# A change to a kernel

A Trainium2 kernel in raw Bass. Each change is traced through the code before it is run; then its result is given, and at the end why.

## The inputs

From the reference program:

~~~python
D_MODEL = 1024
BATCH = 1
SEQ = 512
DEPTH = 1
SSM_GROUP = 16
SSM_WIDTH = D_MODEL // 2
SSM_GROUPS = SSM_WIDTH // SSM_GROUP
SSM_STATE = 64
CONV_WIDTH = D_MODEL
CONV_K = 3
D_FF = 4 * D_MODEL
NORM_EPS = 1e-6
DT_MIN = 1e-3
DT_MAX = 1e-1
SPLIT_SIZES = (SSM_WIDTH, CONV_WIDTH, CONV_WIDTH, CONV_WIDTH, D_MODEL, D_MODEL)
IN_COLS = sum(SPLIT_SIZES)
SPLIT_POINTS = tuple(int(v) for v in np.cumsum(SPLIT_SIZES)[:-1])
CTX_LEN = 256
GRID_W = 64
MIX_W = D_MODEL
F_W = MIX_W // 2
F_GROUPS = 4
F_GROUP_W = F_W // F_GROUPS
DN_W = MIX_W - F_W
DN_HEADS = 4
DK = DN_W // DN_HEADS
DV = DN_W // DN_HEADS
QK_W = DN_HEADS * DK
V_W = DN_HEADS * DV
CONV_CH = 2 * QK_W + V_W
W_IN = F_W + CONV_CH + V_W + 4 * DN_HEADS
CHUNK = 64
N_GROUPS = 4
EXPERTS_PER_GROUP = 8
N_EXPERTS = N_GROUPS * EXPERTS_PER_GROUP
TOP_K = 2
D_EXPERT = D_MODEL // 2
MOE_BLOCK = 128
EPS = 1e-6
_drawn_inputs = setup_inputs
def setup_inputs(seed=0):
    out = dict(first_inputs(seed))
    for name, value in second_inputs(seed + 1).items():
        if name != "x":
            out[name + "_2"] = value
    return out
def setup_inputs(seed=0):
    import zlib
    import numpy as np
    out = dict(_drawn_inputs(seed))
    spreads = {}
    factors = {'lam_re': 64.0,
     'lam_im': 30.208,
     'log_dt': 28.752,
     'ssm_b_re': 39.779,
     'ssm_b_im': 31.544,
     'ssm_c_re': 38.712,
     'ssm_c_im': 40.552,
     'conv_b': 4.546,
     'norm_mlp_g': 2.725,
     'ctx_2': 5.347,
     'c_ctx_2': 8.0,
     'b_mod_2': 4.131,
     'norm1_g_2': 7.313,
     'onorm_g_2': 8.0,
     'norm2_g_2': 4.418,
     'b_group_2': 8.0,
     'b_router_2': 25.938,
     'final_g_2': 8.456}
    for name, (base, spread) in spreads.items():
        noise = np.random.default_rng([zlib.crc32(name.encode()), seed]).standard_normal(out[name].shape)
        drawn = base * np.exp(spread * noise) if base else spread * noise
        out[name] = __import__('jax').numpy.asarray(drawn.astype(out[name].dtype))
    for name, factor in factors.items():
        out[name] = (out[name] * factor).astype(out[name].dtype)
    return out
~~~

## The kernel

This version passes the check below. Parts that the changes do not touch are left out, as marked.

~~~python
from contextlib import ExitStack
import concourse.bass as bass
import numpy as np
from concourse import mybir
F32 = mybir.dt.float32
I32 = mybir.dt.int32
ALU = mybir.AluOpType
ACT = mybir.ActivationFunctionType
AXX = mybir.AxisListType.X
P = 128
D = 1024
T = 512
TC = 256
# ... lines 14 to 21 left out
H = 4
# ... lines 23 to 45 left out
ZPIECES = 12
ZROWS = XROWS // ZPIECES
# ... lines 48 to 80 left out
def dense_plan():
# ... lines 82 to 122 left out
    unit("iz", "DDDD")
# ... lines 124 to 145 left out
NPAIR = 6
BATCH = 3
FILL = {(0, 0): (("ktok", 4), ("vtok", 4)), (0, 1): (("ktok", 5), ("vtok", 5)), (1, 0): (("ktok", 0),),
        (1, 1): (("vtok", 0),), (1, 2): (("ktok", 3),), (1, 3): (("vtok", 3),), (2, 0): (("ktok", 1),),
# ... lines 150 to 158 stand in the diff
    return [(n, s, j) for n in names for s in range(2)]
def delta_counts():
# ... lines 161 to 171 stand in the diff
        inv, i = j < NPAIR, j - 1
        old, lat, more, begun = i >= 0, i >= 2, 0 <= i < NPAIR - 1, i >= 1
        fill = [list(FILL.get((j, n), ())) for n in range(4)]
        merge = lambda n: both((n,), j) if inv else []
        pe += merge("X1") + fill[0]
        pe += [("ks", 0, i)] * begun + [("UA", 0, j)] * inv + [("ks", 1, i)] * begun + [("UA", 1, j)] * inv + fill[1]
        pe += both(("qs",), i) * lat + merge("X2") + fill[2]
        pe += both(("v",), i) * old + merge("U2") + fill[3]
        pe += both(("su",), i) * more + both(("o",), i) * lat
        pe += [("kq", 3, 1), ("kq", 0, 1)] * (j == 2)
        act += merge("X1") + fill[0] + merge("UA") + fill[1]
        act += [("KD", 0, i)] * more + merge("X2") + [("KD", 1, i)] * more + fill[2] + merge("U2") + fill[3]
        if j == BATCH:
            dve += both(("TR",), 3) + both(("TR",), 4) + both(("TR",), 5) + both(("AT",), 5)
# ... lines 186 to 192 stand in the diff
class Count:
    def __init__(self, sem):
        self.sem, self.n = sem, 0
# ... lines 196 to 199 left out
def program(nc, a, out):
    units = dense_plan()
    names = [u for u, _ in units if u[0] != "-"]
    first_group, total = {}, 0
# ... lines 204 to 206 left out
        first_group[name] = total
# ... lines 208 to 217 left out
    with ExitStack() as ctx:
# ... lines 219 to 221 left out
        def sem(name):
            if name not in sems:
                sems[name] = ctx.enter_context(nc.semaphore(name))
            return sems[name]
        K1 = 256
        arena = sb("arena", [P, 193 * K1])
        def at(kib, kib_n):
            return arena[:, int(kib * K1):int((kib + kib_n) * K1)]
# ... lines 230 to 282 left out
        zT = at(152, 8).rearrange("p (h t) -> p h t", h=H)
# ... lines 284 to 288 left out
        sqq = at(96, 8).rearrange("p (h t) -> p h t", h=H)
        U_full = lambda s, i: at(16 + 2 * (3 * s + i % BATCH), 2)
        A_blocks = lambda s, i: at(3 * s + i % BATCH, 1).rearrange("p (h c) -> p h c", h=H)
# ... lines 292 to 300 stand in the diff
        Y = at(42, 4).rearrange("p (i j) -> p i j", i=32)
        Y_TERM = at(46, 1)
        batch_rows = lambda s, i: slice(64 * s + 16 * (i % BATCH), 64 * s + 16 * (i % BATCH) + 16)
# ... lines 304 to 308 left out
        tbuf = at(116, 4).rearrange("p (b t) -> p b t", b=2)
# ... lines 310 to 317 left out
        N_PE, N_ACT, N_DVE, N_POOL = delta_counts()
        V4 = lambda x: x.rearrange("p (h i) -> p h i", h=H)
        S = at(164, 4).rearrange("p (d h e) -> p d h e", d=2, h=H)
# ... lines 321 to 342 left out
        xs = nc.dram_tensor("expert_rows", [XROWS, D], F32, kind="Internal").ap()
        scr = nc.dram_tensor("blocks_out", [24, 4 * SCR_BLOCK], F32, kind="Internal").ap()
        inv = nc.dram_tensor("block_inverses", [96, 1024], F32, kind="Internal").ap()
        shift_rows = nc.dram_tensor("shift_rows", [2 * D], F32, kind="Internal").ap()
        decay = nc.dram_tensor("decay_rows", [48, P], F32, kind="Internal").ap()
# ... lines 348 to 350 left out
        zero = sb("zero", [P, 512])
# ... lines 352 to 420 left out
        def load_unit(eng, name):
            dst, src = unit_view(name)
            eng.dma_start(dst, src).then_inc(sem(f"unit_loaded{slot_of(name)}"), 16)
# ... lines 424 to 442 left out
        def evacuated(eng, g):
            e, n = groups[g]
            eng.wait_ge(sem({"A": "act_evac", "D": "dve_evac"}[e]), n + 1)
        def unit_evacuated(eng, name):
            evacuated(eng, last_group[name] - 1)
        def sp_rows(sp):
# ... lines 449 to 459 left out
            for dst, src in row_loads:
                sp.dma_start(dst, src).then_inc(sem("rows_loaded"), 16)
# ... lines 462 to 513 left out
        def pe_seven(pe, name):
# ... lines 515 to 519 left out
            for m in VISITS:
# ... lines 521 to 532 left out
                bank, nk = seven_bank(name, m), l.shape[1]
# ... lines 534 to 603 left out
        def dve_first(dve, name, between=lambda n: None):
            c11, c12, c21, c22 = (hidden_quarter(name, c) for c in ("11", "12", "21", "22"))
            bank_free(dve, name, "M1")
            for step, (m, dst, x, rows_of_mod) in enumerate((
# ... lines 608 to 610 left out
                nc.vector.tensor_tensor(dst, x, in_two(seven_bank(name, m)), ALU.add).then_inc(sem("seven_dve"), 1)
# ... lines 612 to 653 left out
        def pe_turn(pe, src, nk, tag, first=0):
# ... lines 655 to 661 left out
        def act_turned(act, dst, nk, tag, scale, bias=None, first=0):
# ... lines 663 to 674 left out
        def pe_unit_T(pe, name, src, kn, cols=range(4), width=T):
# ... lines 676 to 679 left out
        def pe_unit_R(pe, name, src, kn, width=512):
# ... lines 681 to 684 left out
        BETA, G, GCUM, EG, NEG, KDEC, ETOT = range(7)
# ... lines 686 to 710 left out
        def dve_mod(dve, ch, do, bank):
            STT, TT = nc.vector.scalar_tensor_tensor, nc.vector.tensor_tensor
            g = first_group["-mc"]
            ps = bank(g)
            mcf = mc[:].rearrange("p a b -> p (a b)")
            for i in range(2):
                ins = TT(mcf[:, 16 * i:16 * i + 16], ps[:, 16 * i:16 * i + 16], c1[:, 2, 16:32], ALU.add)
                if i:
                    ins.then_inc(sem("dve_evac"), 1)
# ... lines 720 to 726 left out
            for i in range(8):
                ps = bank(g + i)
                v = modb[:, 512 * i:512 * i + 512]
                TT(v, ps[:], v, ALU.add).then_inc(sem("dve_evac"), 1)
# ... lines 731 to 734 left out
        def pe_second(pe):
# ... lines 736 to 752 left out
            for name in ("ik", "iv", "iq", "iz", "if"):
                loaded(pe, name)
                g0 = first_group[name]
                for i in range(last_group[name] - g0):
                    src, w = (xT, T) if i < 4 else (hcT, TC)
# ... lines 758 to 766 stand in the diff
                        nc.tensor.matmul(PB[4][:, 24 * d:24 * d + 24], C[("up", "lo")[d]],
                                         gk[:, G, d].rearrange("p c h -> p (c h)"), start=True, stop=True)
                    nc.tensor.matmul(PB[4][:, 48:96], ones, gk[:, G].rearrange("p d c h -> p (d c h)"), start=True,
# ... lines 770 to 781 stand in the diff
                evacuated(pe, g0 + n - 4)
                for c in range(4):
                    l = nc.tensor.matmul(PB[(g0 + n) % 4][:, P * c:P * c + P], fT[:, c, HALF * r + P * k:HALF * r + P * k + P],
                                         C["dft"][:, P * r:P * r + P], start=True, stop=True)
                l.then_inc(sem("group_done"), 1)
            evacuated(pe, g0)
            for c in range(4):
# ... lines 789 to 796 stand in the diff
            for q in range(4):
                b = PB[(g0 + q) % 4]
                evacuated(pe, g0 + q - 4)
                f = slice(P * q, P * q + P)
                for k in range(2):
                    nc.tensor.matmul(b[:, 0:HALF + 1], fy[:, k, 0, f], W["dft"][:, k, 0:HALF + 1], start=(k == 0), stop=False)
                nc.tensor.matmul(b[:, 0:HALF + 1], f_mid[0:1, f], W["dft"][0:1, 2, 0:HALF + 1], start=False, stop=True)
# ... lines 804 to 811 stand in the diff
            mix = [mixF[:, c] for c in range(4)] + [zT[:, c] for c in range(4)]
            def mixed_half(k, h, lo, hi):
                for c in range(lo, hi):
# ... lines 815 to 818 left out
            taken = [S_BANK["o", s, NPAIR - 1] for s in range(2)]
# ... lines 820 to 822 left out
            pe.wait_ge(sem("delta_update"), N_DVE["o", 1, NPAIR - 1])
# ... lines 824 to 866 left out
            both = rt(10).rearrange("p k e -> p (k e)")
            nc.tensor.matmul(PB[g % 4][:, 0:P], C["up_s"], both, start=True, stop=True)
            nc.tensor.matmul(PB[g % 4][:, P:2 * P], ones, both, start=True, stop=True).then_inc(sem("group_done"), 1)
# ... lines 870 to 876 left out
        MERGE_BANK = lambda s, n: PB[2 * s][:, 0:128] if n == "X1" else PB[2 * s][:, 256:512] if n == "U2" else (
# ... lines 878 to 884 left out
        def side_free(pe, u):
            n = S_PE.index(u)
            if u == ("kk", 0, 0):
                pe.wait_ge(sem("delta_evac"), N_ACT["decay"])
            if u == ("kk", 3, 0):
                pe.wait_ge(sem("delta_update"), N_DVE["sums"])
            if n >= 4:
                last = S_PE[n - 4]
                if last == "qnorms":
                    pe.wait_ge(sem("delta_update"), N_DVE["qsums"])
                elif last[0] == "kk":
                    pe.wait_ge(sem("delta_update"), N_DVE[("MU",) + KK_LAST[last]])
                elif last[0] == "kq":
                    pe.wait_ge(sem("delta_update"), N_DVE[("AT",) + KQ_LAST[last]])
                elif last[0] in ("ktok", "vtok"):
                    pe.wait_ge(sem("delta_evac"), N_ACT[last])
                else:
                    read = {"ks": "R", "qs": "QS", "v": "VN", "su": "S", "o": "oq" if last[2] >= 4 else "o"}[last[0]]
                    pe.wait_ge(sem("delta_update"), N_DVE[(read,) + last[1:]])
# ... lines 904 to 911 left out
        def pe_keys(pe, c, batch):
            side_free(pe, ("kk", c, batch))
            heads_product(S_BANK["kk", c, batch], keys(c), keys(c)).then_inc(sem("delta_product"), 1)
        def pe_queries(pe, c, n):
            side_free(pe, ("kq", c, n))
            heads_product(S_BANK["kq", c, n], keys(c), queries(c)).then_inc(sem("delta_product"), 1)
        def pe_delta_first(pe):
            pe.wait_ge(sem("gdiff"), 1)
            nc.tensor.transpose(PB[4][0:48, 0:P], gk[:, GCUM].rearrange("p d c h -> p (d c h)"), ident).then_inc(
                sem("delta_product"), 1)
# ... lines 922 to 926 left out
            l.then_inc(sem("delta_product"), 1)
            for c in KK_IN[0][0]:
                pe_keys(pe, c, 0)
        def pe_query_norms(pe):
# ... lines 931 to 935 left out
                    l = nc.tensor.matmul(S_BANK["qnorms"][:, n:n + 1], sqq[:, h, c * P:(c + 1) * P], ones[:, 0:1], start=True,
                                         stop=True)
            l.then_inc(sem("delta_product"), 1)
        def pe_delta(pe):
            m = half_of
            def turns(j, place):
                for kind, c in FILL.get((j, place), ()):
                    side_free(pe, (kind, c))
                    heads_turn(S_BANK[kind, c], keys(c) if kind == "ktok" else values(c)).then_inc(sem("delta_product"), 1)
            for j in range(NPAIR + 1):
                i = j - 1
                inv, old, lat, more, begun = j < NPAIR, i >= 0, i >= 2, 0 <= i < NPAIR - 1, i >= 1
                rows = lambda b: slice(32 * b, 32 * b + 32)
                def cross1(s):
                    mu, bank = V4(MU(s, j)), MERGE_BANK(s, "X1")
                    pe.wait_ge(sem("delta_update"), N_DVE["TR", s, j])
                    if j:
                        pe.wait_ge(sem("delta_evac"), N_ACT["U2", s, j - 1])
# ... lines 954 to 958 left out
                    l.then_inc(sem("delta_product"), 1)
                def merge1(s):
                    u, bank = U_blocks(s, j), MERGE_BANK(s, "UA")
                    pe.wait_ge(sem("delta_evac"), N_ACT["X1", s, j])
                    if j:
                        pe.wait_ge(sem("delta_evac"), N_ACT["UA", s, j - 1])
# ... lines 965 to 972 left out
                    l.then_inc(sem("delta_product"), 1)
                def cross2(s):
                    mu, bank = V4(MU(s, j)), MERGE_BANK(s, "X2")
                    x, y = slice(64 * s, 64 * s + 64), slice(64 - 64 * s, 128 - 64 * s)
                    pe.wait_ge(sem("delta_evac"), N_ACT["UA", s, j])
                    if j:
                        pe.wait_ge(sem("delta_evac"), N_ACT["X2", s, j - 1])
# ... lines 980 to 982 left out
                    l.then_inc(sem("delta_product"), 1)
                def merge2(s):
                    bank = MERGE_BANK(s, "U2")
                    x, y = slice(64 * s, 64 * s + 64), slice(64 - 64 * s, 128 - 64 * s)
                    pe.wait_ge(sem("delta_evac"), N_ACT["X2", s, j])
# ... lines 988 to 990 left out
                    l.then_inc(sem("delta_product"), 1)
                def old_state(s):
                    side_free(pe, ("ks", s, i))
                    pe.wait_ge(sem("delta_update"), N_DVE["S", s, i - 1])
                    heads_product(S_BANK["ks", s, i], keys(CHUNKS[s][i]), lambda h: S[:, s, h]).then_inc(sem("delta_product"), 1)
                def asked_state(s):
                    side_free(pe, ("qs", s, i))
                    heads_product(S_BANK["qs", s, i], queries(CHUNKS[s][i]), lambda h: S[:, s, h]).then_inc(
                        sem("delta_product"), 1)
                def new_values(s):
                    side_free(pe, ("v", s, i))
                    pe.wait_ge(sem("delta_evac"), N_ACT["U2", s, i])
                    if begun:
                        pe.wait_ge(sem("delta_update"), N_DVE["R", s, i])
                        heads_product(S_BANK["v", s, i], m(U_full(s, i)), m(R_(s, i))).then_inc(sem("delta_product"), 1)
                    else:
                        c = CHUNKS[s][i]
                        pe.wait_ge(sem("delta_evac"), N_ACT["vtok", c])
                        heads_product(S_BANK["v", s, i], m(U_full(s, i)), lambda h: vtok[:, c, h]).then_inc(sem("delta_product"), 1)
                def into_state(s):
                    side_free(pe, ("su", s, i))
                    pe.wait_ge(sem("delta_update"), N_DVE["VN", s, i])
                    pe.wait_ge(sem("delta_evac"), N_ACT["KD", s, i])
                    heads_product(S_BANK["su", s, i], m(KD_[s]), m(VN[s])).then_inc(sem("delta_product"), 1)
                def outputs(s):
                    side_free(pe, ("o", s, i))
                    pe.wait_ge(sem("delta_update"), N_DVE["VN", s, i])
                    pe.wait_ge(sem("delta_update"), N_DVE["AT", s, i])
                    heads_product(S_BANK["o", s, i], m(att(s, i)), m(VN[s])).then_inc(sem("delta_product"), 1)
# ... lines 1020 to 1049 left out
                if j == 2:
                    pe_queries(pe, 3, 1)
                    pe_queries(pe, 0, 1)
        def act_second(act, group):
            def tanh(n):
# ... lines 1055 to 1057 left out
                nc.scalar.activation(tbuf[:, n % 2, 0:w], cbuf[:, n % 2, 0:w], ACT.Tanh, scale=0.5).then_inc(
                    sem("taps_tanh"), 1)
            def raw_in(n):
# ... lines 1061 to 1066 left out
                if i < 4:
                    dst, src = raw[:, n % 2, 1:9, 1:65], PB[g % 4][:].rearrange("p (y x) -> p y x", y=8)
                else:
                    dst, src = rawc[:, n % 2, 1:257], PB[g % 4][:, 0:TC]
                nc.scalar.activation(dst, src, ACT.Copy).then_inc(sem("act_evac"), 1)
# ... lines 1072 to 1097 left out
            nc.scalar.activation(gk[:, ETOT], gk[:, ETOT], ACT.Exp).then_inc(sem("gexp"), 1)
            act.wait_ge(sem("group_done"), last_group["iv"])
            act.wait_ge(sem("qkv_ready"), 20)
            for i in range(H):
# ... lines 1102 to 1123 stand in the diff
                act.wait_ge(sem("group_done"), g + 1)
                dst, src = (fy[:, i // 2, i % 2], PB[g % 4][:]) if i < 4 else (f_mid[0:1], PB[g % 4][0:1])
                nc.scalar.activation(dst, src, ACT.Copy).then_inc(sem("act_evac"), 1)
            for q in range(4):
# ... lines 1128 to 1136 left out
        def act_decay(act, s, i):
            act.wait_ge(sem("row_loaded"), 16 * 2 * BATCH * (i // BATCH + 1))
            if i == 0 and s == 0:
                act.wait_ge(sem("gdiff"), 1)
            e = V4(E(s, i))
            for h in range(H):
                nc.scalar.activation(e[:, h], e[:, h], ACT.Relu, scale=-1.0,
                                     bias=gk[:, GCUM, s, CHUNKS[s][i], h:h + 1]).then_inc(sem("decay_relu"), 1)
            act.wait_ge(sem("decay_relu"), 4 * (2 * i + s) + 4)
            nc.scalar.activation(E(s, i), E(s, i), ACT.Exp, scale=-1.0).then_inc(sem("delta_evac"), 1)
        def act_delta_first(act):
            act.wait_ge(sem("delta_product"), N_PE["decay"])
            nc.scalar.activation(grow, PB[4][0:48, 0:P], ACT.Copy).then_inc(sem("delta_evac"), 1)
        def act_key_root(act):
            act.wait_ge(sem("delta_update"), N_DVE["sums"])
            nc.scalar.activation(kroot, ksum[:, 0:24], ACT.Sqrt, scale=0.25).then_inc(sem("delta_evac"), 1)
        def act_delta(act):
            rows = lambda b: slice(32 * b, 32 * b + 32)
            def turned(j, place):
                for u in FILL.get((j, place), ()):
                    kind, c = u
                    act.wait_ge(sem("delta_product"), N_PE[u])
                    if kind == "ktok":
                        nc.scalar.activation(ktok[:, c].rearrange("p h d -> p (h d)"), S_BANK[u][:], ACT.Copy).then_inc(
                            sem("delta_evac"), 1)
                    else:
                        if c == 4:
                            act.wait_ge(sem("delta_evac"), N_ACT["root"])
# ... lines 1165 to 1167 left out
                        l.then_inc(sem("delta_evac"), 1)
            for j in range(NPAIR + 1):
                i = j - 1
                inv, more = j < NPAIR, 0 <= i < NPAIR - 1
                if inv:
                    for s in range(2):
                        y = PAIRS[s][s][1]
                        act.wait_ge(sem("delta_update"), N_DVE["TR", s, j])
                        nc.scalar.activation(A_blocks(s, j)[rows(y), :, rows(1 - s)], A_blocks(s, j)[rows(y), :, rows(s)],
                                             ACT.Copy).then_inc(sem("block_moved"), 1)
                    for s in range(2):
                        act.wait_ge(sem("delta_product"), N_PE["X1", s, j])
                        ps = MERGE_BANK(s, "X1").rearrange("p (h c) -> p h c", h=H)
                        if j:
                            act.wait_ge(sem("delta_product"), N_PE["UA", s, j - 1])
                        for n, (_, y) in enumerate(PAIRS[s]):
                            l = nc.scalar.activation(X1[rows(y)], ps[rows(y)], ACT.Copy)
                        l.then_inc(sem("delta_evac"), 1)
                turned(j, 0)
                if inv:
                    for s in range(2):
                        act.wait_ge(sem("delta_product"), N_PE["UA", s, j])
# ... lines 1190 to 1195 left out
                        nc.scalar.activation(A_blocks(s, j)[rows(y), :, rows(s)], ps[rows(y), 1], ACT.Copy, scale=-1.0).then_inc(
                            sem("delta_evac"), 1)
                turned(j, 1)
                for s in range(2):
                    if more:
                        c = CHUNKS[s][i]
                        act.wait_ge(sem("delta_evac"), N_ACT["ktok", c])
                        if i:
                            act.wait_ge(sem("delta_product"), N_PE["su", s, i - 1])
# ... lines 1205 to 1208 left out
                        l.then_inc(sem("delta_evac"), 1)
                    if inv and s == 0:
                        for d in range(2):
                            y = slice(64 - 64 * d, 128 - 64 * d)
                            act.wait_ge(sem("delta_product"), N_PE["X2", d, j])
                            if j:
                                act.wait_ge(sem("delta_product"), N_PE["U2", d, j - 1])
                            nc.scalar.activation(X2[y], MERGE_BANK(d, "X2")[y].rearrange("p (h c) -> p h c", h=H), ACT.Copy).then_inc(
                                sem("delta_evac"), 1)
                turned(j, 2)
                if inv:
                    for s in range(2):
                        x, y = slice(64 * s, 64 * s + 64), slice(64 - 64 * s, 128 - 64 * s)
                        act.wait_ge(sem("delta_product"), N_PE["U2", s, j])
                        nc.scalar.activation(V4(U_full(s, j))[x, :, y], MERGE_BANK(s, "U2")[x].rearrange("p (h c) -> p h c", h=H),
                                             ACT.Copy, scale=-1.0).then_inc(sem("delta_evac"), 1)
                turned(j, 3)
        def dve_second(dve, ch, do, bank):
# ... lines 1227 to 1248 left out
            def silu(n):
                name, i, dst, _ = conv_jobs[n]
                w = T if i < 4 else TC
                dve.wait_ge(sem("taps_tanh"), n + 1)
                STT(dst[:, i % 4], tbuf[:, n % 2, 0:w], 1.0, cbuf[:, n % 2, 0:w], ALU.add, ALU.mult).then_inc(
# ... lines 1254 to 1265 left out
            ps = bank(g)[:, 0:96].rearrange("p (c a h) -> p a c h", c=6, h=H)
            dve.wait_ge(sem("wg_loaded"), 48)
            for kind in range(2):
                for d in range(2):
                    ins = V.tensor_copy(gk[:, 7 + kind, d], ps[:, 2 * kind + d])
                    if kind and d:
                        ins.then_inc(sem("dve_evac"), 1)
# ... lines 1273 to 1308 left out
                    TT(gkd(12), gkd(ETOT), gkd(GCUM), ALU.subtract).then_inc(sem("gdiff"), 1)
            silu(19)
            dve_delta_first(dve, do)
# ... lines 1312 to 1350 stand in the diff
            sq = at(144, 8).rearrange("p (a d) -> p a d", a=16)
            do(TT(sq, of, of, ALU.mult))
            V.tensor_reduce(osq[:, 32:48], sq, AXX, ALU.add).then_inc(sem("o_sum"), 1)
# ... lines 1354 to 1360 left out
            TT(rb, bank(g)[:, 0:36], rb, ALU.add).then_inc(sem("dve_evac"), 1)
# ... lines 1362 to 1364 left out
            for h in range(H):
                g = first_group["-ot"] + h
                STT(zT[:, h], bank(g)[:], col(1, 124), zT[:, h], ALU.mult, ALU.mult).then_inc(sem("dve_evac"), 1)
# ... lines 1368 to 1370 left out
            def raw_logits(k):
                V.tensor_copy(lg[:, k], bank(LGG[k])[:, 0:36]).then_inc(sem("dve_evac"), 1)
            for h in range(2):
                for k in range(KT):
# ... lines 1375 to 1378 left out
                    TT(t, wp_bank(k, h)[:], modb[:, c], ALU.mult).then_inc(sem("dve_evac"), 1)
# ... lines 1380 to 1392 left out
            dve_moe(dve, ch, do, bank, lg)
        def dve_delta_first(dve, do):
            V = nc.vector
            dve.wait_ge(sem("delta_product"), N_PE["knorms"])
            V.tensor_scalar(ksum[:, 0:24], PB[5][:, 0:24], 4 * EPS, None, ALU.add).then_inc(sem("delta_update"), 1)
            dve.wait_ge(sem("delta_update"), N_DVE["sums"])
            do(V.reciprocal(kinv, ksum[:, 0:24]))
            beta = gk[:, BETA].rearrange("p d c h -> p d (c h)")
            V.tensor_tensor(beta, beta, kinv.unsqueeze(1).to_broadcast([P, 2, 24]), ALU.mult).then_inc(sem("delta_update"), 1)
            dve.wait_ge(sem("delta_update"), N_DVE["beta"])
        def dve_decayed_keys(dve, s, i):
            u = kk_unit(s, i)
            dve.wait_ge(sem("delta_evac"), N_ACT["E", s, i])
            dve.wait_ge(sem("delta_product"), N_PE[u])
            for h in range(H):
                l = nc.vector.scalar_tensor_tensor(V4(MU(s, i))[:, h], S_BANK[u][:, h * P:(h + 1) * P],
                                                   gk[:, BETA, s, CHUNKS[s][i], h:h + 1], V4(E(s, i))[:, h], ALU.mult, ALU.mult)
            l.then_inc(sem("delta_update"), 1)
        def dve_attention(dve, s, i):
            u = kq_unit(s, i)
            dve.wait_ge(sem("delta_prep"), N_POOL["MK", s, i])
            dve.wait_ge(sem("delta_product"), N_PE[u])
            if i == 5:
                dve.wait_ge(sem("delta_product"), N_PE["ks", 1, 1])
            nc.vector.tensor_tensor(att(s, i), E(s, i), S_BANK[u][:], ALU.mult).then_inc(sem("delta_update"), 1)
        def dve_blocks(dve, do, batch):
            V = nc.vector
            n, lo = BLOCK_ROWS, slice(64, BLOCK_ROWS)
            dve.wait_ge(sem("blocks_in"), 16 * 2 * BATCH * (batch + 1))
            do(V.tensor_copy(BL[lo], Y[lo].rearrange("p b a -> p a b")))
            do(V.memset(at(42, 4)[0:n], 0.0))
            do(V.memset(at(42, 4)[0:n, 0:1024:33], 1.0))
        def dve_substitute(dve, do, lo, hi):
            TT, n = nc.vector.tensor_tensor, BLOCK_ROWS
            for i in range(lo, hi):
                r, w = 31 - i, i + 1
                term = Y_TERM[0:n, 0:r * w].rearrange("p (r w) -> p r w", r=r)
                do(TT(term, BL[0:n, i, w:32].unsqueeze(2).to_broadcast([n, r, w]),
                      Y[0:n, i, 0:w].unsqueeze(1).to_broadcast([n, r, w]), ALU.mult))
                ins = TT(Y[0:n, w:32, 0:w], Y[0:n, w:32, 0:w], term, ALU.subtract)
                if i == 30:
                    ins.then_inc(sem("delta_update"), 1)
                else:
                    do(ins)
        def dve_turned_blocks(dve, s, j):
            dve.wait_ge(sem(f"blocks_back{j % BATCH}"), 32 * (j // BATCH + 1))
            dst, src = (U_blocks(s, j), A_blocks(s, j)[:, :, 0:32]) if s == 0 else (A_blocks(s, j)[:, :, 32:64], U_blocks(s, j))
            nc.vector.transpose(dst, src).then_inc(sem("delta_update"), 1)
# ... lines 1441 to 1449 stand in the diff
            for j in range(NPAIR + 1):
                i = j - 1
                old, lat, more, begun = i >= 0, i >= 2, 0 <= i < NPAIR - 1, i >= 1
# ... lines 1453 to 1457 left out
                    dve.wait_ge(sem("delta_evac"), N_ACT["vtok", c])
# ... lines 1459 to 1461 left out
                    ins.then_inc(sem("delta_update"), 1)
# ... lines 1463 to 1465 left out
                        dve.wait_ge(sem("delta_update"), N_DVE["o", s, i - 1])
# ... lines 1467 to 1482 left out
                    ins.then_inc(sem("delta_update"), 1)
                def outputs(s):
                    product("o", s, i)
                    dve.wait_ge(sem("delta_update"), N_DVE["QS", s, i])
                    ps, o = V4(S_BANK["o", s, i][:]), oacc[:, CHUNKS[s][i]]
                    if i < 4:
                        TT(o, V4(QS[s]), ps, ALU.add).then_inc(sem("delta_update"), 1)
                    else:
                        TT(V4(QS[s]), V4(QS[s]), ps, ALU.add).then_inc(sem("delta_update"), 1)
                        dve.wait_ge(sem("delta_update"), N_DVE["oq", s, i])
                        TT(o, o, V4(QS[s]), ALU.add).then_inc(sem("delta_update"), 1)
                if j == BATCH:
                    for k in range(BATCH, NPAIR):
                        dve_turned_blocks(dve, 0, k)
                        dve_turned_blocks(dve, 1, k)
                    dve_attention(dve, 0, 5)
                    dve_attention(dve, 1, 5)
                for n, (step, on) in enumerate(((residual, begun), (values_out, old), (state, more), (outputs, lat))):
# ... lines 1501 to 1506 left out
                    if (j, n) in SUBST:
                        dve_substitute(dve, do, at_step, at_step + SUBST[j, n])
                        at_step += SUBST[j, n]
            dve.wait_ge(sem("delta_update"), N_DVE["o", 1, NPAIR - 1])
# ... lines 1511 to 1517 left out
        def slot_pair(i, k, h, n=256):
            x, y = W_SLOT[3 * i % 8], W_SLOT[(3 * i + 1) % 8]
            base = arena[:, 0:1]
            return bass.AP(tensor=base.tensor, offset=min(x, y) * K1 + 512 * k + n * h,
# ... lines 1522 to 1526 left out
        def sp_delta(sp):
            def rows_in(i):
                for s in range(2):
                    r = 24 * s + 4 * CHUNKS[s][i]
                    sp.dma_start(E(s, i), decay[r:r + 4].rearrange("(o h) p -> o (h p)", o=1).to_broadcast([P, 4 * P])).then_inc(
                        sem("row_loaded"), 16)
            def blocks_out(s, i):
                k = 3 * s + i % BATCH
                n = 3 * s + i
                sp.wait_ge(sem("delta_update"), N_DVE["MU", s, i])
                sp.dma_start(scr[4 * k:4 * k + 4, 0:P * P].rearrange("h (p c) -> p h c", p=P), V4(MU(s, i))).then_inc(
                    sem(f"blocks_out{s}"), 16)
            def blocks_back_in(s, i):
                k = 3 * s + i % BATCH
                sp.wait_ge(sem(f"blocks_out{s}"), 16 * (i + 1))
                src = scr[4 * k:4 * k + 4].rearrange("q (b x) -> (q b) x", b=4)[:, 0:32 * P].rearrange(
                    "r (i c) -> r i c", c=P)[:, :, 0:32]
                sp.dma_start((Y if s else BL)[batch_rows(s, i)], src).then_inc(sem("blocks_in"), 16)
            def batch_in(b):
                tiles = [(s, i) for i in range(BATCH * b, BATCH * b + BATCH) for s in range(2)]
                for n, (s, i) in enumerate(tiles):
                    blocks_out(s, i)
                    if n:
                        blocks_back_in(*tiles[n - 1])
                blocks_back_in(*tiles[-1])
            def inverses_out(b):
# ... lines 1553 to 1567 stand in the diff
            sp.wait_ge(sem("taps_done"), 20)
            for i in range(BATCH):
                rows_in(i)
            sp.wait_ge(sem("delta_prep"), N_POOL["BL"])
            batch_in(0)
            sp.wait_ge(sem("group_done"), last_group["iz"])
            for i in range(BATCH, NPAIR):
# ... lines 1575 to 1582 stand in the diff
            dst = xs[ZROWS * j:ZROWS * (j + 1)].rearrange("(p r) (u c) -> p (r u) c", p=P, u=2)
            sp.dma_start(dst, zero[:].unsqueeze(1).to_broadcast([P, 2 * ZROWS // P, 512])).then_inc(sem("xs_zeroed"), 16)
        def sp_experts(sp):
            names3 = ("w_gate_2", "w_up_2", "w_down_2")
            one = lambda m, e: a[names3[m]][0][e] if isinstance(e, int) else a[names3[m]][0][bass.ds(e, 1)].rearrange(
# ... lines 1588 to 1597 left out
            sp.wait_ge(sem("delta_product"), N_PE["U2", 1, NPAIR - 1])
            load_unit(sp, "wp1")
            sp.wait_ge(sem("delta_product"), N_PE["su", 1, NPAIR - 2])
            load(0, 0)
            sp.wait_ge(sem("delta_update"), N_DVE["o", 1, NPAIR - 1])
# ... lines 1603 to 1614 left out
            def overflow(b):
                e = sp.value_load(ovi[0:1, bass.ds(b, 1)], min_val=0, max_val=NE - 1)
# ... lines 1617 to 1633 left out
        def pool_delta(pool, pc):
# ... lines 1635 to 1638 left out
            pool.wait_ge(sem("group_done"), last_group["iz"])
            nc.gpsimd.memset(at(0, 6), 0.0).then_inc(sem("delta_prep"), 1)
            def masked(s, i):
                pool.wait_ge(sem("delta_update"), N_DVE["MU", s, i])
# ... lines 1643 to 1647 left out
            for j in range(NPAIR):
                for s in range(2):
                    pool.wait_ge(sem("delta_update"), N_DVE["TR", s, j])
                    if j >= BATCH:
                        pool.wait_ge(sem("delta_product"), N_PE["v", s, j - BATCH])
# ... lines 1653 to 1659 left out
        def pool_experts(pool):
            pool.wait_ge(sem("xs_zeroed"), 16 * ZPIECES)
            pool.wait_ge(sem("routed"), ROUTED["idx"])
            for k in range(KT):
                pool.wait_ge(sem("xm_ready"), k + 1)
                for r in range(2):
                    pool.indirect_dma_start(xs, bass.IndirectOffsetOnAxis(ap=idx[:, r, k:k + 1], axis=0), xm[k], None).then_inc(
# ... lines 1667 to 1714 left out
            for j in range(2 * KT):
# ... lines 1716 to 1718 left out
                pool.indirect_dma_start(YG[j % 3], None, xs, bass.IndirectOffsetOnAxis(ap=idx[:, 2 + r, k:k + 1], axis=0)).then_inc(
# ... lines 1720 to 1895 left out
        def dve_experts(dve, do, between, first_only=False):
# ... lines 1897 to 1981 left out
        def act_moe(act):
            act.wait_ge(sem("delta_update"), N_DVE["o", 1, NPAIR - 1])
# ... lines 1984 to 1997 left out
            act.wait_ge(sem("xs_zeroed"), 16 * ZPIECES)
# ... lines 1999 to 2016 left out
        def dve_moe(dve, ch, do, bank, lg):
# ... lines 2018 to 2037 left out
            elm, eq, hot1, hot2, both = rt(5), rt(6), rt(8), rt(9), rt(10)
# ... lines 2039 to 2048 left out
            V.tensor_copy(at(160, 8)[:, P * 11:P * 13], bank(g)[:, 0:2 * P]).then_inc(sem("dve_evac"), 1)
# ... lines 2050 to 2459 left out
        def _(dve):
# ... lines 2461 to 2476 left out
                TS(xT[:, c], PB[c][:], gain_col[:, c:c + 1], None, ALU.mult).then_inc(sem("dve_evac"), 1)
# ... lines 2478 to 2607 left out
            def bank(g):
                dve.wait_ge(sem("group_done"), g + 1)
                return PB[g % 4]
# ... lines 2611 to 2614 left out
                STT(VT[:, c], ps[:], b_in_col(20 + 4 * h + c), VT[:, c], ALU.add, ALU.mult).then_inc(sem("dve_evac"), 1)
# ... lines 2616 to 2625 left out
                STT(YB[:, 4 * h + c], ps[:], b_in_col(4 + 4 * h + c), CT[:, c], ALU.add, ALU.mult).then_inc(sem("dve_evac"), 1)
# ... lines 2627 to 2630 left out
                STT(GC[:, 4 * h + c], GC[:, 4 * h + c], 1.0, ps[:], ALU.add, ALU.mult).then_inc(sem("dve_evac"), 1)
# ... lines 2632 to 2660 left out
            def merge(h, i):
                ga, gb = (x[:, 2 * i:2 * i + 2] for x in GAB[h])
                both = slice(4 * h + 2 * i, 4 * h + 2 * i + 2)
# ... lines 2664 to 2693 left out
                TS(xT[:, c], bank(g0 + c)[:], col(1, c), None, ALU.mult).then_inc(sem("dve_evac"), 1)
# ... lines 2695 to 2813 left out
~~~

## The check

Each version is built for the chip and then run in the instruction-level simulator with its race detector on. The run must end, and the outputs must be finite and agree with the reference within bounds. A version can fail by a data race, a semaphore race, a deadlock, NaN or inf, wrong values, a read of memory that it has not written, or a refusal by the build. The simulator fills memory that was never written with NaN and refuses most reads of bytes that still belong to an earlier tile.

## Change 1, to the kernel above

~~~diff
--- before.py
+++ after.py
@@ -150,9 +150,9 @@
         (2, 1): (("vtok", 1),), (2, 2): (("ktok", 2),), (2, 3): (("vtok", 2),)}
 PAIRS = (((0, 1), (2, 3)), ((1, 0), (3, 2)))
 KK_IN = (((4, 5), (0, 3)), ((1, 2), (3, 0)))
-FOLD_STEPS = (0, 5, 12, 19, 27)
-FOURIER_STEPS = (0, 0, 0, 4, 8)
-SUBST = {(0, 0): 12, (1, 1): 4, (1, 2): 3, (2, 0): 2, (2, 1): 2}
+FOLD_STEPS = (2, 10, 17, 24, 31)
+FOURIER_STEPS = (7, 9, 11, 13, 15)
+SUBST = {(0, 0): 12, (1, 1): 2, (1, 2): 2}
 BLOCK_ROWS = 112
 SCR_BLOCK = 32 * P + 32
 def both(names, j):
@@ -161,11 +161,11 @@
     pe, act, dve, pool = [], [], [], []
     kk = lambda b, half: [("kk", c, b) for c in KK_IN[b][half]]
     tiles = lambda lo, hi: [(s, i) for i in range(lo, hi) for s in range(2)]
-    pe += ["decay", "knorms"] + kk(0, 0) + kk(0, 1) + [("kq", 0, 0), ("kq", 3, 0), "qnorms"] + kk(1, 0) + kk(1, 1)
-    pe += [("kq", 1, 0), ("kq", 2, 0)]
+    pe += ["decay", "knorms"] + kk(0, 0) + kk(0, 1) + [("kq", 0, 0), ("kq", 3, 0)] + kk(1, 0) + kk(1, 1)
+    pe += ["qnorms", ("kq", 1, 0), ("kq", 2, 0)]
     act += ["decay"] + [("E", s, i) for s, i in tiles(0, NPAIR)] + ["root"]
-    dve += ["sums", "beta"] + [("MU", s, i) for s, i in tiles(0, BATCH)] + [("AT", 0, 2), ("AT", 1, 2), ("Y", 0), "qsums"]
-    dve += [("MU", s, i) for s, i in tiles(BATCH, NPAIR)] + both(("TR",), 0) + both(("TR",), 1) + both(("TR",), 2)
+    dve += ["sums", "beta"] + [("MU", s, i) for s, i in tiles(0, BATCH)] + [("AT", 0, 2), ("AT", 1, 2), ("Y", 0)]
+    dve += [("MU", s, i) for s, i in tiles(BATCH, NPAIR)] + ["qsums"] + both(("TR",), 0) + both(("TR",), 1) + both(("TR",), 2)
     dve += both(("AT",), 3) + both(("AT",), 4)
     pool += ["BL", "AZ"] + [("MK", s, i) for s, i in tiles(2, NPAIR)][:-1]
     for j in range(NPAIR + 1):
@@ -186,7 +186,7 @@
         dve += both(("R",), i) * begun + both(("QS",), i) * lat + both(("VN",), i) * old + both(("S",), i) * more
         for s in range(2):
             dve += [("oq", s, i)] * (i >= 4) + [("o", s, i)] * lat
-        if j == BATCH - 1:
+        if j == BATCH - 2:
             dve.append(("Y", 1))
         pool += merge("UF") + [("MK", 1, NPAIR - 1)] * (j == 0)
     return [{name: n + 1 for n, name in enumerate(x)} for x in (pe, act, dve, pool)]
@@ -292,9 +292,9 @@
         U_blocks = lambda s, i: at(6 + 0.5 * (3 * s + i % BATCH), 0.5).rearrange("p (h c) -> p h c", h=H)
         X1 = at(47, 0.5).rearrange("p (h c) -> p h c", h=H)
         X2 = at(9, 1).rearrange("p (h c) -> p h c", h=H)
-        MU_AT = ((48, 50, 52, 38, 10, 30), (54, 56, 58, 40, 28, 110))
+        MU_AT = ((48, 50, 52, 38, 10, 30), (54, 56, 58, 40, 28))
         E_AT = ((188, 38, 184, 12, 188, 124), (190, 40, 186, 14, 190, 126))
-        MU = lambda s, i: at(MU_AT[s][i], 2)
+        MU = lambda s, i: zero[:] if (s, i) == (1, NPAIR - 1) else at(MU_AT[s][i], 2)
         E = lambda s, i: at(E_AT[s][i], 2)
         att = lambda s, i: at(160 + 2 * s, 2) if i == 5 else E(s, i)
         BL = at(60, 4).rearrange("p (i j) -> p i j", i=32)
@@ -758,9 +758,15 @@
                     m = i % 4
                     pe_group(pe, g0 + i, PB[(g0 + i) % 4][:, 0:w], [W[name][:, k, m * P:(m + 1) * P] for k in range(KD)],
                              [src[:, k, 0:w] for k in range(KD)])
-                    if (name, i) == ("iz", 2):
+                    if (name, i) == ("iz", 1):
                         for c in KK_IN[0][1]:
                             pe_keys(pe, c, 0)
+                    if (name, i) == ("iz", 2):
+                        pe_queries(pe, 0, 0)
+                        pe_queries(pe, 3, 0)
+                    if name == "if" and i in (1, 2):
+                        for c in KK_IN[1][i - 1]:
+                            pe_keys(pe, c, 1)
                 if name == "iv":
                     pe.wait_ge(sem("g_ready"), 1)
                     for d in range(2):
@@ -770,12 +776,7 @@
                                      stop=True).then_inc(sem("g_sums"), 1)
                 if name == "iq":
                     pe_delta_first(pe)
-                if name == "iz":
-                    pe_queries(pe, 0, 0)
-                    pe_queries(pe, 3, 0)
             pe_query_norms(pe)
-            for c in KK_IN[1][0]:
-                pe_keys(pe, c, 1)
             unit_evacuated(pe, "if")
             g0 = first_group["-fa"]
             for n, (k, r) in enumerate(((0, 0), (0, 1), (1, 0), (1, 1))):
@@ -789,8 +790,8 @@
                 l = nc.tensor.matmul(PB[(g0 + 4) % 4][0:1, P * c:P * c + P], fT[:, c, HALF:HALF + 1], C["dft"][:, 0:P], start=True,
                                      stop=True)
             l.then_inc(sem("group_done"), 1)
-            for c in KK_IN[1][1]:
-                pe_keys(pe, c, 1)
+            pe_queries(pe, 1, 0)
+            pe_queries(pe, 2, 0)
             unit_evacuated(pe, "-fa")
             loaded(pe, "dft")
             g0 = first_group["dft"]
@@ -804,8 +805,6 @@
                 for k in range(2):
                     l = nc.tensor.matmul(b[:, HALF + 1:T], fy[:, k, 1, f], W["dft"][:, k, HALF + 1:T], start=(k == 0), stop=(k == 1))
                 l.then_inc(sem("group_done"), 1)
-            pe_queries(pe, 1, 0)
-            pe_queries(pe, 2, 0)
             unit_evacuated(pe, "dft")
             pe_delta(pe)
             g = first_group["-gs"]
@@ -1102,22 +1101,20 @@
                 nc.scalar.activation(sqq[:, i], qT[:, i], ACT.Square).then_inc(sem("sq_ready"), 1)
             tiles = [(s, i) for i in range(NPAIR) for s in range(2)]
             for c in range(4):
-                act_decay(act, *tiles[c])
+                for n in range(2 * c, min(2 * c + 2, 2 * BATCH)):
+                    act_decay(act, *tiles[n])
                 g = first_group["iz"] + c
                 act.wait_ge(sem("group_done"), g + 1)
                 if c >= 2:
                     evacuated(act, g - 2)
                 nc.scalar.activation(tbuf[:, c % 2], PB[g % 4][:], ACT.Tanh, scale=0.5).then_inc(sem("z_tanh"), 1)
-            act_decay(act, *tiles[4])
-            act_decay(act, *tiles[5])
             for c in range(4):
                 g = first_group["if"] + c
                 act.wait_ge(sem("group_done"), g + 1)
                 nc.scalar.activation(fT[:, c, 0:T:HALF], PB[g % 4][:, 0:T:HALF], ACT.Copy).then_inc(sem("fold_ends"), 1)
                 nc.scalar.activation(fold[:, c], PB[g % 4][:, HALF:T], ACT.Copy).then_inc(sem("fold_ends"), 1)
-                act_decay(act, *tiles[6 + c])
-            act_decay(act, *tiles[10])
-            act_decay(act, *tiles[11])
+                for n in range(2 * BATCH + 2 * c, min(2 * BATCH + 2 * c + 2, 2 * NPAIR)):
+                    act_decay(act, *tiles[n])
             act_key_root(act)
             for i in range(5):
                 g = first_group["-fa"] + i
@@ -1312,39 +1309,48 @@
             dve.wait_ge(sem("gexp"), 3)
             do(TS(gkd(NEG), gkd(EG), -1.0, None, ALU.mult))
             tiles = [(s, i) for i in range(NPAIR) for s in range(2)]
-            for c in range(4):
-                dve_decayed_keys(dve, *tiles[c])
-                g = first_group["iz"] + c
+            def gated_z(c):
                 dve.wait_ge(sem("z_tanh"), c + 1)
-                STT(zT[:, c], tbuf[:, c % 2], 1.0, bank(g)[:], ALU.add, ALU.mult).then_inc(sem("dve_evac"), 1)
-            dve_decayed_keys(dve, *tiles[4])
-            dve_decayed_keys(dve, *tiles[5])
+                STT(zT[:, c], tbuf[:, c % 2], 1.0, bank(first_group["iz"] + c)[:], ALU.add, ALU.mult).then_inc(sem("dve_evac"), 1)
+            for c in range(BATCH):
+                dve_decayed_keys(dve, *tiles[2 * c])
+                dve_decayed_keys(dve, *tiles[2 * c + 1])
+                gated_z(c)
             dve_attention(dve, 0, 2)
             dve_attention(dve, 1, 2)
             dve_blocks(dve, do, 0)
+            dve_substitute(dve, do, 0, FOLD_STEPS[0])
+            gated_z(3)
             for c in range(4):
                 dve_substitute(dve, do, FOLD_STEPS[c], FOLD_STEPS[c + 1])
+                if c == 3:
+                    dve_decayed_keys(dve, *tiles[6])
+                    dve_decayed_keys(dve, *tiles[7])
                 dve.wait_ge(sem("fold_ends"), 2 * c + 2)
                 ps = PB[(first_group["if"] + c) % 4]
                 TT(fT[:, c, 1:HALF], ps[:, 1:HALF], fold[:, c, HALF - 1:0:-1], ALU.add)
                 TT(fT[:, c, HALF + 1:T], ps[:, 1:HALF], fold[:, c, HALF - 1:0:-1], ALU.subtract).then_inc(sem("dve_evac"), 1)
-            dve_substitute(dve, do, FOLD_STEPS[4], 31)
+            for n in range(8, 11):
+                dve_decayed_keys(dve, *tiles[n])
+            dve.wait_ge(sem("xs_zeroed"), 16 * ZPIECES)
+            dve_decayed_keys(dve, *tiles[11])
             dve.wait_ge(sem("delta_product"), N_PE["qnorms"])
             V.tensor_scalar(ksum[:, 24:40], S_BANK["qnorms"][:, 0:16], 4 * EPS, None, ALU.add).then_inc(sem("delta_update"), 1)
             dve.wait_ge(sem("delta_update"), N_DVE["qsums"])
             do(V.tensor_scalar(qeps, ksum[:, 24:40], EPS * P, None, ALU.mult))
-            for n in range(6, 12):
-                dve_decayed_keys(dve, *tiles[n])
             for j in range(BATCH):
                 for s in range(2):
                     dve_turned_blocks(dve, s, j)
+            for j in (3, 4):
+                for s in range(2):
+                    dve_attention(dve, s, j)
+            dve_blocks(dve, do, 1)
+            dve_substitute(dve, do, 0, FOURIER_STEPS[0])
             for q in range(4):
                 dve.wait_ge(sem("fold_ends"), 8 + 2 * q + 2)
                 ps = PB[(first_group["dft"] + q) % 4]
                 TT(mixF[:, q, 1:HALF], ps[:, 1:HALF], fold[:, q, 1:HALF], ALU.add)
                 TT(mixF[:, q, T - 1:HALF:-1], ps[:, 1:HALF], fold[:, q, 1:HALF], ALU.subtract).then_inc(sem("dve_evac"), 1)
-                if q == 1:
-                    dve_blocks(dve, do, 1)
                 dve_substitute(dve, do, FOURIER_STEPS[q], FOURIER_STEPS[q + 1])
             dve_delta(dve, do)
             of = oacc.rearrange("p k h d -> p (k h) d")
@@ -1441,9 +1447,6 @@
         def dve_delta(dve, do):
             V = nc.vector
             TT, TS, STT = V.tensor_tensor, V.tensor_scalar, V.scalar_tensor_tensor
-            for j in (3, 4):
-                for s in range(2):
-                    dve_attention(dve, s, j)
             at_step = FOURIER_STEPS[4]
             def product(*step):
                 dve.wait_ge(sem("delta_product"), N_PE[step])
@@ -1553,15 +1556,15 @@
                 sp.wait_ge(sem("delta_update"), N_DVE["Y", b])
                 for s in range(2):
                     sp.dma_start(inv[48 * s:48 * s + 48], Y[64 * s:64 * s + 48]).then_inc(sem("inverses_out"), 16)
-                sp.wait_ge(sem("inverses_out"), 32 * (b + 1))
-                for i in range(BATCH * b, BATCH * b + BATCH):
-                    for s in range(2):
-                        k = 3 * s + i % BATCH
-                        if i >= BATCH:
-                            sp.wait_ge(sem("delta_product"), N_PE["U2", s, i - BATCH])
-                        src = bass.AP(tensor=inv.tensor, offset=16 * k * 1024, ap=[[32, P], [4 * 1024, H], [1, 32]])
-                        dst = U_blocks(s, i) if s else A_blocks(s, i)[:, :, 0:32]
-                        sp.dma_start(dst, src).then_inc(sem(f"blocks_back{i % BATCH}"), 16)
+            def inverses_in(i):
+                sp.wait_ge(sem("inverses_out"), 32 * (i // BATCH + 1))
+                for s in range(2):
+                    k = 3 * s + i % BATCH
+                    if i >= BATCH:
+                        sp.wait_ge(sem("delta_product"), N_PE["U2", s, i - BATCH])
+                    src = bass.AP(tensor=inv.tensor, offset=16 * k * 1024, ap=[[32, P], [4 * 1024, H], [1, 32]])
+                    dst = U_blocks(s, i) if s else A_blocks(s, i)[:, :, 0:32]
+                    sp.dma_start(dst, src).then_inc(sem(f"blocks_back{i % BATCH}"), 16)
             sp.wait_ge(sem("delta_evac"), N_ACT["decay"])
             sp.dma_start(decay, grow).then_inc(sem("decay_stored"), 16)
             sp.wait_ge(sem("decay_stored"), 16)
@@ -1575,8 +1578,17 @@
                 rows_in(i)
             sp.wait_ge(sem("delta_prep"), N_POOL["AZ"])
             inverses_out(0)
-            batch_in(1)
+            blocks_out(0, 3)
+            blocks_out(1, 3)
+            for i in range(BATCH):
+                inverses_in(i)
+                for s in range(2):
+                    blocks_back_in(s, BATCH + i)
+                    if i < BATCH - 1:
+                        blocks_out(s, BATCH + i + 1)
             inverses_out(1)
+            for i in range(BATCH, NPAIR):
+                inverses_in(i)
         def zero_rows(sp, j):
             if j == 0:
                 sp.wait_ge(sem("zero_ready"), 1)
~~~

### Trace

**Step 1, the hunks.**
1. Constants: FOLD_STEPS, FOURIER_STEPS, SUBST.
2. `delta_counts`: "qnorms" moves behind the batch-1 kk units on PE, "qsums" behind all MU on DVE.
3. ("Y",1) is counted at j == 1.
4. MU(1,5) moves from KiB 110 to `zero[:]`.
5. `pe_second`: kk and kq products are placed inside iz and if, and kq 1, 2 follow -fa.
6. ACT: E tiles go two per group.
7. DVE: MU, z, folds, AT 3 and 4, and batch-1 blocks are reordered, with a new wait on `xs_zeroed`.
8. `dve_delta` loses its AT loop.
9. SP: `inverses_in` is split off and batch 1 is interleaved.

**Step 2, PE order against its list.** Listed: decay, knorms, kk4, kk5, kk0, kk3 (batch 0), kq0, kq3, kk1, kk2, kk3, kk0 (batch 1), qnorms, kq1, kq2. Emitted: `pe_delta_first` gives decay, knorms, kk4, kk5. After iz 1 come `KK_IN[0][1]` = (0,3), and after iz 2 kq0 and kq3. After if 1 come `KK_IN[1][0]` = (1,2), after if 2 (3,0). Then qnorms, and kq1, kq2 after -fa. Equal.

**Step 3, side banks.** `side_free` special-cases kk0 and kk3 of batch 0 and looks back four units, so the unit list starts at kk4 and four banks rotate. kq0 waits the last MU of kk4, kq3 that of kk5. kk1/b1 waits kk0/b0's MU, kk2/b1 waits kk3/b0's. kk3/b1 and kk0/b1 wait AT(.,2). qnorms follows kk1/b1, kq1 follows kk2/b1, kq2 follows kk3/b1. ktok4 follows kk0/b1, vtok4 qnorms. Every reader is named by count, so each bank is handed over after its read, as the PSUM page of the Trainium skill demands: two engines on one bank and quadrant collide. The call inside `pe_query_norms` is left out. The definitions of S_PE, CHUNKS and KK_LAST are left out too; the reading of them comes from KK_IN and the special cases.

**Step 4, can PE and DVE block each other in iz?** ACT c=0: E0, E1, tanh 0; c=1: E2, E3, tanh 1; c=2: E4, E5, tanh 2; c=3: `range(6, 6)` is empty, tanh 3. DVE: MU0, MU1, z0, MU2, MU3, z1, MU4, MU5, z2. The PE wait at kq0 after iz 2 needs MU2 and MU3, which need kk4, kk5, E2, E3 and z0; all come from PE work already issued. MU4 and MU5 need kk0 and kk3, issued after iz 1. AT(0,2) needs MK, MK needs the pool's AZ, and AZ needs all of iz; iz 3 waits on nothing behind AT. The chain ends.

**Step 5, if.** `dve_blocks(0)` waits `blocks_in` 96, which SP's `batch_in(0)` supplies from MU0 to MU5. Then substitute 0..2 and z3. PE's if groups reuse the iz banks and so need z0 to z3; kk3/b1 after if 2 needs AT(0,2), earlier on DVE than z3. DVE evacuation order is z0..z3, then folds 0..3, the group order. ACT after fold c takes tiles 6+2c and 7+2c: 6,7; 8,9; 10,11; then empty. `decay_relu` still expects 4*(2i+s)+4 in tile order. E6 waits `row_loaded` 192; SP's `rows_in(3..5)` follow batch 0, where MU(s,0) has been waited, so E(s,4) over E(s,0) at KiB 188 is safe.

**Step 6, DVE counts.** FOLD_STEPS: 0-2, 2-10, 10-17, 17-24, 24-31. At c=3 i=30 increments Y0, then MU6 and MU7, then 8..10, 11, then qsums, TR 0..2, AT 3, AT 4. The list has Y0, MU 3..5, qsums, TR, AT 3, AT 4. Equal.
FOURIER_STEPS: 0-7, then 7-9, 9-11, 11-13, 13-15; `at_step` = 15, plus 12 at (0,0) = 27, plus 2 at (1,1) = 29, plus 2 at (1,2) = 31. So Y1 comes in j=1 after S(.,0); outputs are off there. The list puts Y1 at the end of j=1. Equal. In the old constants the sum ended at (2,1), before S(.,1), while the list had it after. That cannot loosen the PE's waits there, because PE's X1 at j=3 waits TR(0,3), behind both. The new code has no such gap.

**Step 7, SP and the shared Y, BL and scr.** Does batch 1 land in Y before inverses 0 have left? `inverses_out(0)` waits Y0 and issues two reads; `inverses_in(0)` waits `inverses_out` 32 before the first `blocks_back_in`. The full count is what the DMA page of the Trainium skill requires for completion. scr slot 0 is rewritten by `blocks_out(0,3)`: its earlier read is complete, because Y0 follows DVE's wait on `blocks_in` 96.
`blocks_out{s}`: back_in(s,3) waits 64, then out(s,4); back_in(s,4) waits 80, then out(s,5); back_in(s,5) waits 96. One transfer per semaphore is in flight, so no other increment can fill the count.
DVE's TR(.,2) needs `inverses_in(2)`, behind `blocks_out(1,5)`, which needs MU(1,5), earlier on DVE. `dve_blocks(1)` needs 192, and all twelve returns are issued without a later DVE step. `inverses_in(3..5)` wait 64 and U2(s,0..2), while DVE needs them only at j=3. No cycle.

**Step 8, AT 3 and 4 moved up.** They write E(s,3) and E(s,4) after MK and kq1/kq2. kq2 on PE waits MU(0,5), and PE reaches it after -fa, whose banks need the folds and ACT copies. DVE has issued MU and the folds before AT. The dft groups come after kq2, and DVE waits for them after AT. Consistent.

**Step 9, MU addresses.** MU(0,3) and MU(1,3) at 38 and 40 overwrite E(0,1) and E(1,1), read by MU2 and MU3 earlier on DVE and long landed, since `blocks_in` 96 has been waited. MU at 10, 28 and 30 follow fold 3, hence if 3 done, so weights read by if are no hazard. Formerly these were behind qnorms; qnorms reads sqq at 96-104, disjoint.

**Step 10, MU(1,5) in `zero`.** `zero` is [P, 512] fp32, the width `V4` needs. Its DMA readers are the zeroing pieces, twelve times 16. DVE waits `16 * ZPIECES` just before tile 11, so the overwrite follows all those reads. The question left is who issues the pieces: `zero_rows` runs on SP, and its calls are left out. Were any queued behind `sp_delta`, SP would wait for MU(1,5) while DVE waited for SP. Whether another reader of `zero` follows is also unseen. Nothing printed shows either.

**Step 11, weighing.** Counts, banks, Y reuse and queue orders all close. The riskiest new access is DVE's write of MU(1,5) over `zero`, closed by `dve.wait_ge(sem("xs_zeroed"), 16 * ZPIECES)`; the residual risk is a deadlock there if the zeroing is issued late. The forecast is that the version should pass.

Verdict before the run: it passes the check (chance of passing: 77 in 100).

### Result

The version passed the check. It also gave the right result on a Trainium2 chip.

## Why change 1 passed

A near version failed with a data race:

~~~text
RaceCondition: Single-core race (core 0)
READ(arena) without proper synchronization with prior op WRITE(arena) which is DVE instruction #1306, but this READ is only synchronized with DVE instructions through #1305.
Prior Instruction I-10855 : DVE TensorScalarPtr wait:S[delta_evac]>=22 out=[dt.float32@arena_set+30720:[[49408, 128], [1, 128]]] in=[dt.float32@pb4_set:[[512, 128], [1, 128]], dt.float32@sm_set+212:[[640, 128], [1, 1]], dt.float32@arena_set+26112:[[49408, 128], [1, 128]]] op0=AluOpType.mult reverse0=False op1=AluOpType.add reverse1=False apply_transpose=False is_tensor_scalar_addr=False is_scalar_tensor_tensor=True is_tensor_tensor_scan=False negate_second_output=False 
[cut]
~~~

From that version to this one:

~~~diff
--- before.py
+++ after.py
@@ -187,5 +187,5 @@
         for s in range(2):
             dve += [("oq", s, i)] * (i >= 4) + [("o", s, i)] * lat
-        if j == BATCH - 1:
+        if j == BATCH - 2:
             dve.append(("Y", 1))
         pool += merge("UF") + [("MK", 1, NPAIR - 1)] * (j == 0)
~~~

The easiest place to break was the numbering of `("Y", 1)`. The new constants run 15 steps up to `at_step`, then 12, 2 and 2 by `SUBST`, so step 30 of the second batch is issued at (1, 2). Its increment of `delta_update` therefore follows both `S` of i = 0 and precedes `R` of i = 1. `if j == BATCH - 2:` lists it exactly there.

The near version lists it at j = 2. Then `N_DVE["R", 0, 1]` equals the count that Y's own last subtraction reaches, one early, and `pe.wait_ge(sem("delta_update"), N_DVE["R", s, i])` can pass before R is written.

The message fits. The write, #1306, waits `delta_evac` >= 22, which counts out to vtok of chunk 5. It is a multiply-add from PSUM into the arena, likely the first head of R(0, 1). #1305 is then likely Y's last subtraction, and the cut reader is likely the `new_values` product. The message gives the race; the one-early number comes from the code.

What orders the write of MU(1, 5) behind the zeroing DMAs that read `zero` is `dve.wait_ge(sem("xs_zeroed"), 16 * ZPIECES)`.

The trace in hindsight. Step 6 decided it: 15 + 12 + 2 + 2 = 31 places Y1 after S(., 0), which matches the new list. Its remark on the old constants also recounts: Y ended at (2, 1), only the two `S` of i = 1 were numbered early, and their PE users follow X1 at j = 3, which waits TR. Steps 3, 4 and 8 rested on S_PE, CHUNKS and the last-user tables, which are left out; step 9 assumed where the weights lie; step 10 left open the calls of `zero_rows` and later readers of `zero`. The passing run and the chip result settle those doubts for this version, the feared deadlock included.

To carry over. When work that increments a shared counting semaphore moves between loop trips, recount its place in the issued order against the list that gives each wait its number. An entry listed too late makes every wait between the two places pass one increment early.
